# A change to a kernel

A Trainium2 kernel in raw Bass. Each change is traced through the code before it is run; then its result is given, and at the end why.

## The inputs

From the reference program:

~~~python
D_MODEL = 1024
BATCH = 1
SEQ = 256
DEPTH = 1
D_MIX = D_MODEL
D_CONV = D_MIX // 2
CONV_GROUPS = 8
D_GLA = D_MIX - D_CONV
GLA_HEADS = 4
HEAD_V = D_GLA // GLA_HEADS
HEAD_K = HEAD_V // 2
D_GLA_K = GLA_HEADS * HEAD_K
GATE_RANK = 16
GATE_NORMALIZER = 16.0
CHUNK = 64
D_FF = 2816
CONV_WIDTH = 3
EPS = 1e-6
SPLIT_SIZES = (D_CONV, D_CONV, D_CONV,
               D_GLA_K, D_GLA_K, D_GLA, D_GLA,
               GATE_RANK, GATE_RANK)
D_IN = sum(SPLIT_SIZES)
QBLK = 128
P_DIM = 256
MLA_HEADS = 8
Q_LORA = 256
KV_LORA = 128
NOPE_D = 64
ROPE_D = 32
V_D = 64
ROPE_THETA = 10000.0
ML_HEADS = 4
ML_HD = 128
ML_W = ML_HEADS * ML_HD
CONV_K = 4
MIX_W = MLA_HEADS * V_D + ML_W
IN_W = Q_LORA + KV_LORA + ROPE_D + ML_W + ML_W + ML_HEADS + ML_HEADS
N_GROUPS = 4
EXPERTS_PER_GROUP = 8
N_EXPERTS = N_GROUPS * EXPERTS_PER_GROUP
TOP_K = 2
D_EXPERT = 256
MOE_BLK = 128
_drawn_inputs = setup_inputs
def setup_inputs(seed=0):
    out = dict(first_inputs(seed))
    for name, value in second_inputs(seed + 1).items():
        if name != "x":
            out[name + "_2"] = value
    return out
def setup_inputs(seed=0):
    import zlib
    import numpy as np
    out = dict(_drawn_inputs(seed))
    spreads = {}
    factors = {'gate_bias_fwd': 2.871,
     'gate_bias_bwd': 2.804,
     'q_norm_g_2': 8.0,
     'kv_norm_g_2': 7.984,
     'conv_b_2': 3.882,
     'b_igate_2': 64.0,
     'mh_norm_g_2': 13.791,
     'ml_skip_2': 24.863,
     'b_router_group_2': 64.0,
     'b_router_expert_2': 42.057,
     'norm_ple_g_2': 64.0,
     'norm_ffn_g_2': 6.189}
    for name, (base, spread) in spreads.items():
        noise = np.random.default_rng([zlib.crc32(name.encode()), seed]).standard_normal(out[name].shape)
        drawn = base * np.exp(spread * noise) if base else spread * noise
        out[name] = jnp.asarray(drawn.astype(out[name].dtype))
    for name, factor in factors.items():
        out[name] = (out[name] * factor).astype(out[name].dtype)
    return out
~~~

## The kernel

This version passes the check below. Parts that the changes do not touch are left out, as marked.

~~~python
from contextlib import ExitStack
import numpy as np
import concourse.bass as bass
from concourse import mybir
F32 = mybir.dt.float32
F32R = mybir.dt.float32r
BF16 = mybir.dt.bfloat16
I32 = mybir.dt.int32
ALU = mybir.AluOpType
ACT = mybir.ActivationFunctionType
AX = mybir.AxisListType.X
P = 128
SEQ = 256
TB = SEQ // P
D = 1024
KD = D // P
# ... lines 17 to 19 left out
CH = 64
# ... lines 21 to 50 left out
def build(nc, a, out):
    with ExitStack() as ctx:
        sems = {}
        STEPS = {
# ... lines 55 to 61 stand in the diff
                         ("pw_done", 4), ("half_back", 1)),
            "act_mix1": (("lr_ready", 1), ("q_ready", 1), ("ln_ready", 1), ("k_ready", 1), ("v_ready", 2),
# ... lines 64 to 68 left out
                         ("floor_ready", 1), ("raw_ready", 3), ("wexp_ready", 1), ("raw_late", 3), ("wexp_late", 3),
                         ("mv_ready", 2), ("e_ready", 6), ("pT_ready", 1), ("ple_turned", 2)),
# ... lines 71 to 84 stand in the diff
                          ("pw_ready", 4)),
        }
        shared = {}
        for group, steps in STEPS.items():
            base = 0
            for step, count in steps:
                shared[step] = (group, base)
                base += count
        def at(name, n):
            return n + shared[name][1] if name in shared else n
        def sig(name):
            name = shared[name][0] if name in shared else name
            if name not in sems:
                sems[name] = ctx.enter_context(nc.semaphore(name))
            return sems[name]
        def sb(name, shape, dt=F32):
            return ctx.enter_context(nc.sbuf_tensor(name, shape, dt))
        ps = ctx.enter_context(nc.psum_tensor("ps", [P, 8, 512], F32))
        x_tok = sb("x_tok", [P, TB, D])
        hh_at = -(-nc.sbuf_base // 32) * 32
        hh = sb("hh", [P, 2 * TB * D])
        hn = hh[:, 0:TB * D].rearrange("p (b d) -> p b d", b=TB)
        hT = hh[:, TB * D:2 * TB * D].rearrange("p (k t) -> p k t", k=KD)
# ... lines 108 to 124 left out
        stat = sb("stat", [P, 64])
        small = sb("small", [P, 48])
        cw = sb("cw", [P, 132])[:]
        arena_at = -(-nc.sbuf_base // 32) * 32
        NAR = 19072 - (arena_at // 4 + 19072) % 8
        arena = sb("arena", [P, NAR])
# ... lines 131 to 133 left out
        def rounded(name, base, word, n):
            return nc.alloc_sbuf_tensor_at(name, [P, n], F32R, offset=base + 4 * word).ap()
# ... lines 136 to 140 left out
        off = [0]
        def take(n):
            o = off[0]
            off[0] += n
            assert off[0] <= NAR, off
            return arena[:, o:o + n]
        def v3(t, a_):
            return t.rearrange("p (a b) -> p a b", a=a_)
# ... lines 149 to 182 left out
        h1 = [v3(rounded("h1_high", junk_at, 0, 2 * D), KD), v3(rounded("h1_low", hh_at, 0, 2 * D), KD)]
        y1 = [v3(rounded("y1_high", arena_at, NAR - UNIT, 2 * D), KD), v3(rounded("y1_low", hh_at, 2 * D, 2 * D), KD)]
        off[0] = 0
        iot0 = take(SEQ + CAP + 1)
        iot = iot0[:, 1:]
        ustrict = take(P)
# ... lines 189 to 192 left out
        quarter = v3(take(32), 2)
        pos = take(2)
        off[0] += -off[0] % 8
# ... lines 196 to 204 stand in the diff
        PTOK = off[0] - 512
        frow3 = tmpP.rearrange("p a b c -> p (a b c)")[0:44, 0:3 * P].rearrange("r (t c) -> r t c", t=3)
        FRONT = NAR - 4 * UNIT
        assert off[0] <= FRONT
        off[0] = FRONT
# ... lines 210 to 213 left out
        KEEP = off[0]
        assert (arena_at // 4 + KEEP) % 8 == 0
        w_up_parts = rounded("w_up_parts", arena_at, KEEP, 8192).rearrange("p (c part k n) -> p c part k n", c=4, part=2, k=KD)
        w_up_hl = [w_up_parts[:, :, part] for part in range(2)]
        uact_hl = [v4(t, 2, 2) for t in split_pair("uact", arena_at, KEEP + 8192, 1024)]
        hT_hl = [v3(t, KD) for t in split_pair("hT", W_at, 0, 2048)]
# ... lines 220 to 222 left out
        off[0] = KEEP
        csq = take(256)
        nmax, rsum = (v3(take(16), TB) for _ in range(2))
        off[0] += 16
        off[0] += 208
# ... lines 228 to 237 left out
        kTa = v3(take(2048), A_HEADS)
        assert off[0] <= KEEP + UNIT
# ... lines 240 to 246 stand in the diff
        off[0] = KEEP + 2 * UNIT
        szT = v3(take(1024), 4)
# ... lines 249 to 251 left out
        assert off[0] <= NAR
        off[0] = FRONT
        qTa = v3(take(2048), A_HEADS)
        v2 = v4(take(TB * A_HEADS * (VD + 1)), TB, A_HEADS)
        gat = v3(take(3 * 256), 3)
        assert off[0] <= KEEP
# ... lines 258 to 262 left out
        SA = ((0, 0, 4, 4), (1, 0, 2, 6), (1, 2, 2, 7), (0, 4, 4, 5), (1, 4, 2, 0), (1, 6, 2, 1))
        ST = ((0, 0, 2), (0, 2, 2), (1, 0, 4), (0, 4, 2), (0, 6, 2), (1, 4, 4))
        ST_BANK = (3, 7, 0, 1, 3, 7)
        PV = ((0, 0, 4), (0, 1, 5), (1, 0, 6), (1, 1, 7))
# ... lines 267 to 285 left out
        off[0] = ROUTE
# ... lines 287 to 339 left out
        def par_c(name, i, n=1):
            c = col[name] + i
            return par[:, c:c + n]
# ... lines 343 to 384 left out
        OUT_PARTS = ((0, 0, 512, 5), (1, 0, 512, 7), (0, 512, 1024, 4), (1, 512, 768, 6), (1, 768, 1024, 0))
# ... lines 386 to 405 left out
        KV_AT = (((5, 0), (1, 0), (5, 256)), ((0, 0), (6, 0), (0, 256)))
# ... lines 407 to 410 left out
        def _(sp):
# ... lines 412 to 523 left out
            for b, half, name, count in ((0, 1, "out_half", 1), (0, 0, "out_half", 2), (1, 0, "out_ready", 1), (1, 1, "out_half", 3)):
                sp.wait_ge(sig(name), count)
                o = slice(512 * half, 512 * half + 512)
                sp.dma_start(out[0, b * P:(b + 1) * P, o], hn[:, b, o]).then_inc(sig("stored"), 16)
            sp.wait_ge(sig("stored"), 64)
        @block.gpsimd
        def _(pool):
# ... lines 531 to 542 left out
            pool.affine_select(out=mask2[:, 0, :], in_=mask2[:, 0, :], compare_op=ALU.is_ge, fill=0.0, base=0,
                               pattern=[[1, P]], channel_multiplier=-1).then_inc(sig("mask_cut"), 1)
            pool.affine_select(out=mask2[:, 1, :], in_=mask2[:, 1, :], compare_op=ALU.is_ge, fill=0.0, base=0,
                               pattern=[[-1, P]], channel_multiplier=1).then_inc(sig("mask_cut"), 1)
            pool.wait_ge(sig("mask_cut"), 2)
            pool.affine_select(out=mask2[:, :, 0:CH], in_=mask2[:, :, 0:CH], compare_op=ALU.is_ge, fill=0.0,
                               base=CH - 1, pattern=[[0, 2], [0, CH]], channel_multiplier=-1).then_inc(sig("mask_cut"), 1)
            pool.affine_select(out=mask2[:, :, CH:P], in_=mask2[:, :, CH:P], compare_op=ALU.is_ge, fill=0.0,
                               base=-CH, pattern=[[0, 2], [0, CH]], channel_multiplier=1).then_inc(sig("mask_cut"), 1)
            pool.wait_ge(sig("dense_high"), 1)
            pool.tensor_tensor(piece(panel_hl(0)[1], 0, 0), piece(panel(0), 0, 0),
                               piece(panel_hl(0)[0], 0, 0).bitcast(F32), ALU.subtract).then_inc(sig("q_low"), 1)
# ... lines 555 to 561 stand in the diff
            for i in range(ROPE // 2):
                inv = float(np.float32(1.0) / np.float32(np.float32(THETA) ** (np.float32(2 * i) / np.float32(ROPE))))
                pool.memset(invf[:, i:i + 1], inv).then_inc(sig("cleared2"), 1)
                n += 1
                pool.wait_ge(sig("cleared2"), n)
# ... lines 567 to 585 stand in the diff
            pool.memset(mrow[0:1, P:3 * P], NEG).then_inc(sig("mask_built"), 1)
            pool.wait_ge(sig("down_high"), 2 * (NPAIR - 1) + 1)
            pool.tensor_tensor(last_dn[1][0], DN[0][:, 0], last_dn[0][0].bitcast(F32), ALU.subtract).then_inc(sig("last_low"), 1)
            pool.wait_ge(sig("last_low"), at("last_low", 1))
            pool.wait_ge(sig("mlp_done"), 1)
            pool.memset(xmT[:, :, 0:3], 0.0).then_inc(sig("edges_ready"), 1)
# ... lines 592 to 598 stand in the diff
                o = (slice(None), slice(2 * q, 2 * q + 2))
                pool.wait_ge(sig("dense_high"), 32 + 8 + n + 1)
                pool.tensor_tensor(wo_low[h][o], PAN[4 + h][o], wo_part(h, q).bitcast(F32), ALU.subtract).then_inc(sig("dense_rest"), 1)
# ... lines 602 to 610 left out
            pool.tensor_tensor(xcT[:], xcT[:], par_c("ml_skip_2", 0, 4).unsqueeze(2).broadcast_to([P, 4, SEQ]), ALU.mult)                .then_inc(sig("gates_folded"), 1)
            pool.tensor_tensor(szT[:], szT[:], par_c("mh_norm_g_2", 0, 4).unsqueeze(2).broadcast_to([P, 4, SEQ]), ALU.mult)                .then_inc(sig("gates_folded"), 1)
# ... lines 613 to 622 left out
            for b in range(TB):
                pool.wait_ge(sig("std_ready"), 2 * 4 + b + 1)
                pool.tensor_scalar(stat[:, 16 + b:17 + b], stat[:, 16 + b:17 + b], EPS, None, ALU.add).then_inc(sig("step_clear"), 1)
                pool.wait_ge(sig("step_clear"), 4 + b)
                pool.tensor_tensor(stat[:, 18 + b:19 + b], stat[:, 16 + b:17 + b], minus_half, ALU.pow).then_inc(sig("rple_ready"), 1)
            for b in range(TB):
                pool.wait_ge(sig("sum_ready"), b + 1)
                pool.tensor_tensor(stat[:, 22 + b:23 + b], small[:, 38 + b:39 + b], minus_half, ALU.pow).then_inc(sig("ms_ready"), 1)
        @block.scalar
        def _(act):
# ... lines 633 to 650 left out
            def hand_over(r, b):
                n = 2 * r + b
                for h in range(2):
# ... lines 654 to 657 left out
                    act.activation(junk[:, 512 * h:512 * h + 512], ps[:, 4 + 2 * b + h, :], ACT.Square, scale=D ** -0.5,
                                   accum_out=stat[:, 60 + h:61 + h]).then_inc(sig("ysq_ready"), 1)
                if n == 3:
                    act.wait_ge(sig("am_done"), at("am_done", 1))
# ... lines 662 to 664 left out
                act.activation(stat[:, 42 + 4 * r + b:43 + 4 * r + b], stat[:, 40 + 4 * r + b:41 + 4 * r + b], ACT.Sqrt,
                               bias=stat[:, 61:62]).then_inc(sig("ystd_ready"), 1)
                c = 4 * (r + 1) + b
                for h in range(2):
                    act.wait_ge(sig("xh_ready"), 2 * n + h + 1)
                    act.activation(junk[:, 512 * h:512 * h + 512], x_tok[:, b, 512 * h:512 * h + 512], ACT.Square, scale=D ** -0.5,
                                   accum_out=stat[:, 62 + h:63 + h]).then_inc(sig("xhsq_ready"), 1)
                act.wait_ge(sig("xms_ready"), n + 1)
                act.wait_ge(sig("xhsq_ready"), 2 * n + 2)
                act.activation(stat[:, c + 2:c + 3], stat[:, c:c + 1], ACT.Sqrt, bias=stat[:, 63:64]).then_inc(sig("std_ready"), 1)
                act.wait_ge(sig("rstd_ready"), n + 1)
                act.mul(hn[:, b, 512:D], x_tok[:, b, 512:D], stat[:, c + 2:c + 3]).then_inc(sig("hn_half"), 1)
            def round_h(j):
                b, h = divmod(j, 2)
                act.wait_ge(sig("hT_ready"), 4 + j + 1)
                o = (slice(None), slice(4 * h, 4 * h + 4), slice(b * P, b * P + P))
                act.copy(hT_hl[0][o], hT[o]).then_inc(sig("hT_high"), 1)
# ... lines 682 to 911 left out
            def exp_scores(n):
                b, h, heads, bank = SA[n]
# ... lines 914 to 999 left out
            def turned_ple(j):
                b, h = divmod(j, 2)
                act.wait_ge(sig("hT_done"), 4 * 4 + TURN_ORDER.index(j) + 1)
# ... lines 1003 to 1006 left out
            def round_hp(j):
                b, h = divmod(j, 2)
                o = (slice(None), slice(4 * h, 4 * h + 4), slice(b * P, b * P + P))
                if j % 2:
                    act.wait_ge(sig("hT_ready"), 4 * 4 - 1 + TURN_ORDER.index(j) + 1)
                else:
                    act.wait_ge(sig("ple_turned"), at("ple_turned", j // 2 + 1))
                act.copy(hpT[0][o], hT[o]).then_inc(sig("y1_high"), 1)
            def gated(n):
                b, lo, hi, bank = OUT_PARTS[n]
                act.wait_ge(sig("rple_ready"), b + 1)
                act.wait_ge(sig("pg_done"), n + 1)
                act.activation(sgate[:, b, lo:hi], ps[:, bank, 0:hi - lo], ACT.Sigmoid, scale=stat[:, 18 + b:19 + b]).then_inc(sig("sgate_ready"), 1)
# ... lines 1020 to 1025 left out
            def squares_ple(b):
# ... lines 1027 to 1029 left out
                act.activation((junk[:], hn[:, 0, :])[b], x_tok[:, b, :], ACT.Square, scale=D ** -0.5,
                               accum_out=stat[:, 16 + b:17 + b]).then_inc(sig("std_ready"), 1)
            def scaled(b, half):
# ... lines 1033 to 1035 left out
                act.activation(hn[o], hn[o], ACT.Copy, scale=stat[:, 22 + b:23 + b]).then_inc(sig("out_half"), 1)
# ... lines 1037 to 1039 left out
            act.copy(x_tok[:, 1, 0:512], ps[:, 6, :]).then_inc(sig("xs_ready"), 1)
# ... lines 1041 to 1068 left out
        def _(dve):
# ... lines 1070 to 1073 left out
            def normed(b):
                std = stat[:, 2 + b:3 + b]
                dve.wait_ge(sig("std_ready"), b + 1)
                link(dve.reciprocal(std, std))
                dve.tensor_scalar(hn[:, b, :], x_tok[:, b, :], std, None, ALU.mult).then_inc(sig("hn_ready"), 1)
# ... lines 1079 to 1082 left out
            for j in range(4):
                b, h = divmod(j, 2)
                dve.wait_ge(sig("hT_done"), j + 1)
                dve.tensor_tensor(hT[:, 4 * h:4 * h + 4, b * P:(b + 1) * P], ps[:, j, :].rearrange("p (k t) -> p k t", k=4),
                                  par_c("norm_mix_pre", 4 * h, 4).unsqueeze(2).broadcast_to([P, 4, P]),
                                  ALU.mult).then_inc(sig("hT_ready"), 1)
# ... lines 1089 to 1094 stand in the diff
            def hand_over(r, gain):
                dve.wait_ge(sig("gbc_landed"), 16 * (r + 1))
                for b in range(TB):
                    n = 2 * r + b
                    dve.wait_ge(sig("y_done"), n + 1)
                    for h in (1, 0):
                        if h == 0:
                            dve.wait_ge(sig("ysq_ready"), 2 * n + 1)
                            dve.tensor_scalar(stat[:, 40 + 4 * r + b:41 + 4 * r + b], stat[:, 60:61], EPS, None,
                                              ALU.add).then_inc(sig("yms_ready"), 1)
# ... lines 1105 to 1111 stand in the diff
                    link(dve.reciprocal(ry, ry))
                    dve.wait_ge(sig("yg_ready"), 2 * n + 2)
                    for h in range(2):
                        o = (slice(None), b, slice(512 * h, 512 * h + 512))
                        dve.scalar_tensor_tensor(x_tok[o], hn[o], ry, x_tok[o], ALU.mult, ALU.add).then_inc(sig("xh_ready"), 1)
# ... lines 1117 to 1119 left out
                    dve.wait_ge(sig("xhsq_ready"), 2 * n + 1)
                    dve.tensor_scalar(stat[:, c:c + 1], stat[:, 62:63], EPS, None, ALU.add).then_inc(sig("xms_ready"), 1)
# ... lines 1122 to 1129 stand in the diff
                        for j in (2 * b, 2 * b + 1):
                            lower_h(j)
                if r == 1:
                    turn_out(r + 1, gain, 2)
                    turn_out(r + 1, gain, 3)
            def lower_h(j):
# ... lines 1136 to 1138 left out
                dve.tensor_tensor(hT_hl[1][o], hT[o], hT_hl[0][o].bitcast(F32), ALU.subtract).then_inc(sig("hT_low"), 1)
            for j in range(4):
# ... lines 1141 to 1143 left out
                dve.tensor_tensor(h1[1][o], hT[o], h1[0][o].bitcast(F32), ALU.subtract).then_inc(sig("h1_low"), 1)
            def remainder(n, chunks=range(4)):
                for c in chunks:
                    dve.wait_ge(sig("dense_high"), 4 * n + c + 1)
                    dve.tensor_tensor(piece(panel_hl(n)[1], n, c), piece(panel(n), n, c),
                                      piece(panel_hl(n)[0], n, c).bitcast(F32), ALU.subtract).then_inc(sig("dense_low"), 1)
# ... lines 1150 to 1159 left out
            for d, name in enumerate(("gate_bias_fwd", "gate_bias_bwd")):
                dve.wait_ge(sig("pre_done"), at("pre_done", d + 1))
                dve.tensor_tensor(v3(zz[:, d, :], 2), v3(ps[:, 4 + d, :], 2),
                                  par_c(name, 0, 2).unsqueeze(2).broadcast_to([P, 2, SEQ]), ALU.add).then_inc(sig("z_ready"), 1)
# ... lines 1164 to 1173 left out
            dve.tensor_tensor(v3(tmp[:, 0, :], 8), totf[:, 0:8].unsqueeze(2).broadcast_to([P, 8, CH]),
                              v3(cum[:, 0, :], 8), ALU.subtract).then_inc(sig("rest_half"), 1)
            link(dve.tensor_tensor(tmp[:, 1, :], cum[:, 1, :], la[:, 1, :], ALU.subtract))
            dve.tensor_tensor(v3(cum[:, 1, :], 8), totf[:, 8:16].unsqueeze(2).broadcast_to([P, 8, CH]),
                              v3(tmp[:, 1, :], 8), ALU.subtract).then_inc(sig("cum_ready"), 1)
# ... lines 1179 to 1205 left out
            for k in range(3):
                dve.wait_ge(sig("kv_done"), at("kv_done", 3))
                for d in range(2):
                    bank, o = KV_AT[d][k]
# ... lines 1210 to 1253 left out
            for b in range(TB):
                o = (slice(None), slice(4, 8), slice(b * P, b * P + P))
                dve.wait_ge(sig("y1_high"), b + 2)
                dve.tensor_tensor(y1[1][o], yT[o], y1[0][o].bitcast(F32), ALU.subtract).then_inc(sig("y1_low"), 1)
            remainder(7, (2, 3))
            def split_up(p, q, chunks=range(4)):
                for c in chunks:
                    i, g = divmod(c, 2)
                    dve.wait_ge(sig("up_high"), p * 4 + c + 1)
                    dve.tensor_tensor(w_up_hl[1][:, c], U[q][:, :, g, i * P:(i + 1) * P],
                                      w_up_hl[0][:, c].bitcast(F32), ALU.subtract).then_inc(sig("up_low"), 1)
            split_up(0, 0)
            hand_over(0, "norm_ffn_pre")
            def conv_mlp(p, q, h, more=True):
# ... lines 1268 to 1285 left out
                def lower_down(i):
                    dve.wait_ge(sig("down_high"), p * 2 + i + 1)
                    dve.tensor_tensor(w_dn_hl[1][:, i], DN[q][:, i], w_dn_hl[0][:, i].bitcast(F32),
                                      ALU.subtract).then_inc(sig("down_low"), 1)
# ... lines 1290 to 1313 left out
            for i in range(2):
# ... lines 1315 to 1327 left out
                if i == 0:
                    dve.wait_ge(sig("down_high"), p * 2 + 2)
                    dve.tensor_tensor(last_dn[1][1], DN[0][:, 1], last_dn[0][1].bitcast(F32), ALU.subtract).then_inc(sig("down_low"), 1)
                dve.wait_ge(sig("uact_ready"), p + 2 + i)
                dve.wait_ge(sig("uact_high"), p + 1 + i)
                dve.tensor_tensor(uact_hl[1][:, 0, i], uact[0][:, i], uact_hl[0][:, 0, i].bitcast(F32), ALU.subtract)\
                   .then_inc(sig("uact_low"), 1)
            hand_over(1, "norm_mix_g_2")
            for j in range(4):
# ... lines 1337 to 1339 left out
                dve.tensor_tensor(h1[1][o], hT[o], h1[0][o].bitcast(F32), ALU.subtract).then_inc(sig("hT_low"), 1)
            def lower_xm(c):
                o = (slice(None), slice(None), slice(c * P, c * P + P))
                dve.wait_ge(sig("dense_high"), 32 + c + 1)
                dve.tensor_tensor(xm_low[o], PAN[0][o], proj_high[:, c].bitcast(F32), ALU.subtract).then_inc(sig("dense_low"), 1)
            lower_xm(0)
            dve.wait_ge(sig("small_landed"), 16 * 8)
            dve.wait_ge(sig("const2"), 3)
            TWO_PI = 2 * np.pi
            HI = 6.28125
            LO = float(TWO_PI - HI)
            MAGIC = 12582912.0
            LIM = 3.1415925
            each = quarter.unsqueeze(1).broadcast_to([P, TB, 2, ROPE // 2])
            link(dve.tensor_copy(ptk, pos.bitcast(I32)))
            link(dve.tensor_tensor(ang, ptk.unsqueeze(2).unsqueeze(3).broadcast_to([P, TB, 2, ROPE // 2]),
                                   invf.unsqueeze(1).unsqueeze(1).broadcast_to([P, TB, 2, ROPE // 2]), ALU.mult))
            link(dve.scalar_tensor_tensor(turns, ang, float(1 / TWO_PI), each, ALU.mult, ALU.add))
            link(dve.tensor_scalar(turns, turns, MAGIC, MAGIC, ALU.add, ALU.subtract))
# ... lines 1359 to 1361 left out
            link(dve.tensor_scalar(arg, arg, LIM, -LIM, ALU.min, ALU.max))
            dve.sem_inc(sig("ang_ready"), 1)
            lower_xm(1)
            for b in range(TB):
                dve.wait_ge(sig("c_done"), at("c_done", b + 1))
                dve.tensor_tensor(ift[:, b, :], ps[:, 2 + b, QL + KVL + ROPE:QL + KVL + ROPE + 8], bif,
                                  ALU.add).then_inc(sig("gz_ready"), 1)
            lower_xm(2)
            lower_xm(3)
            dve.wait_ge(sig("cstd_ready"), at("cstd_ready", 1))
            link(dve.reciprocal(stat[:, 48:52], stat[:, 48:52]))
            for b in range(TB):
                for n, o in ((QL, 0), (KVL, QL)):
                    c = 48 + 2 * b + (o > 0)
                    dve.tensor_scalar(cn[:, b, o:o + n], ps[:, 2 + b, o:o + n], stat[:, c:c + 1], None,
                                      ALU.mult).then_inc(sig("cn_ready"), 1)
# ... lines 1378 to 1380 left out
            sin, cos = (sc[:, :, n:n + 1, :].broadcast_to([P] + half) for n in range(2))
# ... lines 1382 to 1384 left out
            for n, op in ((0, ALU.subtract), (1, ALU.add)):
                dve.tensor_tensor(krt.rearrange("p b (d n c) -> p b d n c", d=2, n=2)[:, :, :, n, :],
                                  kro[0][:, :, n:n + 1, :].broadcast_to([P] + half),
                                  kro[1][:, :, n:n + 1, :].broadcast_to([P] + half), op).then_inc(sig("gk_ready"), 1)
            tq = trig.rearrange("p b (d n c) -> p b d n c", d=2, n=2)
            dve.tensor_scalar(tq[:, :, 0], cos, A_SCALE, None, ALU.mult).then_inc(sig("gk_ready"), 1)
# ... lines 1391 to 1394 left out
            ins.then_inc(sig("gk_ready"), 1)
            dve.wait_ge(sig("gln_ready"), at("gln_ready", 1))
            dve.scalar_tensor_tensor(ift[:, :, 4:8], ift[:, :, 4:8], 0.0, flog, ALU.min, ALU.subtract).then_inc(sig("flog_ready"), 1)
            def lower_z(c):
                o = (slice(None), slice(None), slice(c * P, c * P + P))
                dve.wait_ge(sig("dense_high"), 32 + 4 + c + 1)
                dve.tensor_tensor(z_low[o], PAN[1][o], proj_high[:, c].bitcast(F32), ALU.subtract).then_inc(sig("dense_rest"), 1)
            lower_z(0)
            lower_z(1)
            gi, gz, gb = (gat[0:4, n, :] for n in range(3))
            for b in range(TB):
                dve.wait_ge(sig("cT_done"), at("cT_done", b + 1))
                dve.tensor_tensor(cT[:, :, b * P:(b + 1) * P], v3(ps[:, b, 0:384], 3),
                                  par_c("q_norm_g_2", 0, 3).unsqueeze(2).broadcast_to([P, 3, P]), ALU.mult)\
                   .then_inc(sig("cT_ready"), 1)
# ... lines 1410 to 1412 left out
            link(dve.tensor_tensor_scan(gb, onesr[0:4], gz, 0.0, ALU.mult, ALU.add))
# ... lines 1414 to 1419 stand in the diff
                raw, high, low = latent_piece(j)
                dve.wait_ge(sig("lat_high"), at("lat_high", j + 1))
                dve.tensor_tensor(low, raw, high.bitcast(F32), ALU.subtract).then_inc(sig("lat_low"), 1)
            def conv2(h, tap_done, done):
                dve.wait_ge(sig(tap_done), at(tap_done, h % 2 + 1))
                for tap in range(1, 4):
                    ins = dve.scalar_tensor_tensor(xcT[:, h, :], xmT[:, h, tap:tap + 256], par_c("conv_w_2", 4 * tap + h), xcT[:, h, :],
# ... lines 1427 to 1436 left out
            dve.wait_ge(sig("edges_ready"), 1)
# ... lines 1438 to 1441 left out
            dve.tensor_copy(ufl, ps[:, 6, 8:16]).then_inc(sig("ucol_ready"), 1)
# ... lines 1443 to 1477 left out
            def divide(h):
# ... lines 1479 to 1487 left out
                dve.tensor_tensor(hmt.rearrange("p b (h e) -> p b h e", h=4)[:, :, h, :], nd[:, :, 0:128],
                                  den.unsqueeze(2).broadcast_to([P, 2, P]), ALU.mult).then_inc(sig("hm_ready"), 1)
# ... lines 1490 to 1494 left out
            def attended(n):
                b, hq, bank = PV[n]
# ... lines 1497 to 1500 left out
                dve.tensor_tensor(v3(otok[:, b, 256 * hq:256 * hq + 256], 4), o[:, :, 0:VD],
                                  r.unsqueeze(2).broadcast_to([P, 4, VD]), ALU.mult).then_inc(sig("o_ready"), 1)
            def lower_out(n, k, b, src):
                o = (slice(None), slice(k, k + 4), slice(b * P, b * P + P))
                dve.wait_ge(sig("y1_high"), 3 + n + 1)
                dve.tensor_tensor(h1[1][o], src, h1[0][o].bitcast(F32), ALU.subtract).then_inc(sig("y1_low"), 1)
# ... lines 1507 to 1622 left out
            def lower_slots(half, n):
                bank, name = ((3, "ypa_ready"), (2, "ypb_ready"))[half]
# ... lines 1625 to 1686 left out
            def lower_hp(j):
# ... lines 1688 to 1690 left out
                dve.tensor_tensor(hpT[1][o], hT[o], hpT[0][o].bitcast(F32), ALU.subtract).then_inc(sig("y1_low"), 1)
            def lower_gate(n):
# ... lines 1693 to 1695 left out
                dve.tensor_tensor(wpg_low[h][o], wpg[h][o], wpg_high[h][o].bitcast(F32), ALU.subtract).then_inc(sig("dense_rest"), 1)
            def turned_ple(j):
                b, h = divmod(j, 2)
                dve.wait_ge(sig("hT_done"), 4 * 4 + TURN_ORDER.index(j) + 1)
                dve.tensor_tensor(hT[:, 4 * h:4 * h + 4, b * P:(b + 1) * P], v3(ps[:, TURN_BANK[j], :], 4),
                                  par_c("norm_ple_g_2", 4 * h, 4).unsqueeze(2).broadcast_to([P, 4, P]),
                                  ALU.mult).then_inc(sig("hT_ready"), 1)
            dve.wait_ge(sig("half_back"), at("half_back", rounds))
            for b in range(TB):
                dve.tensor_copy(x_tok[:, b, 512:D], ps[:, 5 + 2 * b, :]).then_inc(sig("x_ready"), 1)
# ... lines 1706 to 1709 left out
            dve.tensor_copy(x_tok[:, 0, 0:512], ps[:, 4, :]).then_inc(sig("x_ready"), 1)
# ... lines 1711 to 1724 left out
            def finished(n):
# ... lines 1726 to 1729 left out
                dve.tensor_tensor(x_tok[o], x_tok[o], sgate[o], ALU.add).then_inc(sig("xo_ready"), 1)
            def weighted(n):
# ... lines 1732 to 1734 left out
                dve.tensor_tensor(hn[o], x_tok[o], gbc[:, lo:hi], ALU.mult).then_inc(sig("weight_ready"), 1)
# ... lines 1736 to 1750 left out
            dve.tensor_scalar(hn[:, 1, 0:512], hn[:, 1, 0:512], stat[:, 23:24], None, ALU.mult).then_inc(sig("out_ready"), 1)
        @block.tensor
        def _(pe):
            def keep_busy(bank, n):
                for _ in range(n):
                    pe.matmul(ps[:, bank, :], zb[:, 0:P], zb[:], start=True, stop=True, skip_group_check=True)
            pe.wait_ge(sig("cleared"), 5)
            keep_busy(4, 6)
            pe.wait_ge(sig("ident_ready"), 1)
            pe.wait_ge(sig("rows_landed"), 16)
            pe.transpose(ps[:, 7, 0:NROW], prow[0:NROW, :], ident[0:NROW, 0:NROW]).then_inc(sig("par_done"), 1)
            keep_busy(4, 6)
            def turn_h(r, b, halves=range(2)):
# ... lines 1764 to 1774 stand in the diff
                pe.matmul(o, lhs[0], rhs[0], start=first, stop=False, skip_group_check=True)
                pe.matmul(o, lhs[0], rhs[1], start=False, stop=False, skip_group_check=True)
                return pe.matmul(o, lhs[1], rhs[0], start=False, stop=last_k, skip_group_check=True)
            def project_T(n, tile, bank, signal):
                for i in range(2):
                    pe.wait_ge(sig("dense_low"), 4 * n + tile + i + 1)
                    o = slice((tile + i) * P, (tile + i + 1) * P)
                    for k in range(KD):
                        w = [t[:, tile + i, k, :] if n == 0 else t[:, k, o] for t in panel_hl(n)]
                        last = product(ps[:, bank, 256 * i:256 * i + 256], w,
                                       [t[:, k, :] for t in h1], k == 0, k == KD - 1)
                last.then_inc(sig(signal), 1)
            for j in range(4):
                b, h = divmod(j, 2)
                pe.wait_ge(sig("hn_ready"), b + 1)
                for k in range(4):
                    last = pe.transpose(ps[:, j, k * P:(k + 1) * P], hn[:, b, (4 * h + k) * P:(4 * h + k + 1) * P], ident[:])
                last.then_inc(sig("hT_done"), 1)
# ... lines 1793 to 1798 left out
            for b in range(TB):
                for k in range(KD):
                    if k % 4 == 0:
                        pe.wait_ge(sig("hT_ready"), 2 * b + k // 4 + 1)
# ... lines 1803 to 1850 left out
            for k in range(3):
                for d in range(2):
                    c = (k, 3 - k)[d]
                    b, r = c // 2, 64 * (c % 2)
                    bank, o = KV_AT[d][k]
# ... lines 1856 to 1991 left out
            def down_last(b, i):
                pe.wait_ge(sig("uact_low"), NPAIR + i)
                if i == 0:
                    pe.wait_ge(sig("last_low"), at("last_low", 1))
# ... lines 1996 to 2013 left out
            last.then_inc(sig("am_done"), 1)
            pe.wait_ge(sig("y_done"), 4)
# ... lines 2016 to 2033 stand in the diff
            def tiles(low, banks, ready, base, signals, behind, between):
                for h in range(2):
                    for i in range(2):
                        c = 2 * h + i
                        pe.wait_ge(sig(ready), base + c + 1)
# ... lines 2039 to 2045 left out
            tiles(xm_low, (6, 7), "dense_low", 32, ("xm_done", "xm_done"), 0, compressed_done)
            pe.wait_ge(sig("cn_ready"), at("cn_ready", 4))
            for b in range(TB):
                for k in range(3):
                    last = pe.transpose(ps[:, b, k * P:(k + 1) * P], cn[:, b, k * P:(k + 1) * P], ident[:])
                last.then_inc(sig("cT_done"), 1)
            pe.wait_ge(sig("gk_ready"), at("gk_ready", 4))
# ... lines 2053 to 2058 left out
                    last = pe.transpose(ps[0:4, 5, 256 * n + b * P:256 * n + (b + 1) * P], ift[:, b, 4 * n:4 * n + 4], ident[:])
            last.then_inc(sig("turned_done"), 1)
# ... lines 2061 to 2068 stand in the diff
                pe.wait_ge(sig("gates_ready"), at("gates_ready", 1))
                pe.wait_ge(sig("xm_ready"), at("xm_ready", 2))
                for n, row in ((0, 0), (1, 2)):
                    for b in range(TB):
                        o = 8 * n + 4 * b
                        last = pe.transpose(ps[:, 6, o:o + 4], gat[0:4, row, b * P:(b + 1) * P], ident[0:4, 0:4])
                last.then_inc(sig("gT_done"), 1)
                spread_max(0)
            tiles(z_low, (2, 3), "dense_rest", 0, ("z2_done", "z2_late"), 2, turn_gates)
# ... lines 2078 to 2080 left out
            pe.wait_ge(sig("ct_low"), at("ct_low", 1))
            for hp in range(4):
                if hp % 2 == 0:
                    pe.wait_ge(sig("lat_low"), at("lat_low", hp // 2 + 1))
# ... lines 2085 to 2092 left out
            pe.wait_ge(sig("lat_low"), at("lat_low", 3))
            for i in range(2):
                pe.wait_ge(sig(("ucol_ready", "gi_ready")[i]), at(("ucol_ready", "gi_ready")[i], 1))
# ... lines 2096 to 2117 left out
            def scores(n):
                b, h, heads, bank = SA[n]
# ... lines 2120 to 2169 left out
            def attend(n):
                b, hq, bank = PV[n]
# ... lines 2172 to 2343 left out
            def down_half(n, g, j, fs=range(2)):
                half, bank = ((1, 2), (0, 3))[j]
# ... lines 2346 to 2489 left out
~~~

## The check

Each version is built for the chip and then run in the instruction-level simulator with its race detector on. The run must end, and the outputs must be finite and agree with the reference within bounds. A version can fail by a data race, a semaphore race, a deadlock, NaN or inf, wrong values, a read of memory that it has not written, or a refusal by the build. The simulator fills memory that was never written with NaN and refuses most reads of bytes that still belong to an earlier tile.

## Change 1, to the kernel above

~~~diff
--- before.py
+++ after.py
@@ -55,7 +55,7 @@
             "pe_mix1": (("par_done", 1), ("turned_par", 1), ("lr_done", 1), ("q_done", 1), ("pre_done", 2), ("k_done", 1), ("v_done", 2), ("gc_done", 2),
                         ("scores_done", 4), ("kot_done", 2), ("gv_done", 2), ("kv_done", 3), ("gb_done", 2),
                         ("o_done", 2), ("go_done", 2), ("onT_done", 2), ("u_done", 3), ("u_turned", 1)),
-            "pe_mix2": (("am_done", 1), ("c_done", 2), ("xm_done", 2), ("cT_done", 2), ("turned_done", 1), ("z2_done", 1),
+            "pe_mix2": (("am_done", 1), ("turn_first", 2), ("c_done", 2), ("xm_done", 2), ("cT_done", 2), ("turned_done", 1), ("z2_done", 1),
                         ("gT_done", 1), ("negM_done", 1), ("z2_late", 1), ("negM_late", 1), ("qa_done", 4), ("ka_done", 2), ("v2_done", 2),
                         ("mq_done", 2), ("sa_done", 3), ("sa_late", 3), ("mv_done", 2)),
             "pe_route": (("oT_done", 2), ("hmT_done", 2), ("pT_done", 1), ("y2_done", 1), ("y2_half", 1), ("y2_late", 1), ("logits_done", 2), ("rank_done", 1),
@@ -71,14 +71,14 @@
             "dve_mix1": (("params_out", 3), ("z_ready", 2), ("rest_half", 1), ("cum_ready", 1), ("qk_ready", 6), ("PT_ready", 4),
                          ("m_ready", 2), ("conv_a", 9), ("ya_ready", 1), ("oms_ready", 1), ("on_ready", 2),
                          ("yb_ready", 2)),
-            "dve_mix2": (("gz_ready", 2), ("cn_ready", 4), ("gk_ready", 4), ("cT_ready", 2),
-                         ("gates_ready", 1), ("ct_low", 1), ("lat_low", 3), ("conv2_done", 2), ("ucol_ready", 1),
+            "dve_mix2": (("hn_first", 1), ("hT_first", 2), ("gz_ready", 2), ("cn_ready", 4), ("gk_ready", 4), ("cT_ready", 2),
+                         ("gates_ready", 1), ("split_high", 1), ("split_low", 1), ("ct_low", 1), ("lat_low", 3), ("conv2_done", 2), ("ucol_ready", 1),
                          ("conv2_late", 2), ("qr_ready", 2), ("qr_late", 2),
                          ("max_ready", 6)),
             "landed_root": (("q0_landed", 16), ("uq_landed", 32)),
             "landed_root2": (("q1_landed", 16), ("wqk_landed", 16), ("wm_landed", 16)),
             "pool_root": (("q_low", 1),),
-            "pool_low": (("const2", 5), ("last_low", 1)),
+            "pool_low": (("const2", 9), ("last_low", 1)),
             "landed_late": (("xm_landed", 16), ("last_landed", 16)),
             "landed_later": (("zw_landed", 16), ("gate_landed", 16)),
             "dve_route": (("hmn_ready", 8), ("ym_ready", 2), ("sel_ready", 2), ("msub_ready", 1), ("first_count", 1), ("gsub_ready", 1),
@@ -196,9 +196,11 @@
         cwp = [take(12) for _ in range(2)]
         bns = v3(take(48), 8)
         ROUTE = off[0]
-        sel4 = v3(take(512), 4)
+        sel4 = v3(rounded("sel4", arena_at, off[0], 512), 4)
+        off[0] += 512
         cmask = take(256)
         onesr = take(256)
+        picked = v3(arena[:, ROUTE + 512:ROUTE + 1024], 4)
         off[0] += 144
         counts = take(P).bitcast(BF16)
         ptok = v3(take(512), 2)
@@ -240,7 +242,10 @@
         off[0] = KEEP + UNIT
         cT = v3(take(768), 3)
         xmT = v3(take(4 * 259), 4)
-        off[0] += 512
+        off[0] += 4
+        assert (arena_at // 4 + off[0]) % 8 == 0
+        maxima = rounded("maxima", arena_at, off[0], 256)
+        off[0] += 508
         am = v3(take(512), M_HEADS)
         vext = take(2 * 4 * 129).rearrange("p (b h e) -> p b h e", b=2, h=4)
         assert off[0] <= KEEP + 2 * UNIT
@@ -555,7 +560,7 @@
             pool.wait_ge(sig("q_low"), 1)
             pool.wait_ge(sig("x_ready"), 2)
             n = 0
-            for t, v in ((sel4, 0.0), (cmask, 0.0), (ustrict, 1.0), (onesr[0:4], 1.0), (quarter[:, 0, :], 0.0), (quarter[:, 1, :], 0.25)):
+            for t, v in ((sel4.bitcast(F32), 0.0), (picked, 0.0), (ustrict, 1.0), (quarter[:, 0, :], 0.0), (quarter[:, 1, :], 0.25)):
                 pool.memset(t, v).then_inc(sig("cleared2"), 1)
                 n += 1
                 pool.wait_ge(sig("cleared2"), n)
@@ -567,19 +572,26 @@
             pool.iota(iot0, pattern=[[1, SEQ + CAP + 1]], base=0, channel_multiplier=0,
                       allow_small_or_imprecise_dtypes=True).then_inc(sig("cleared2"), 1)
             pool.wait_ge(sig("cleared2"), n + 1)
-            pool.affine_select(out=sel4[0:4], in_=sel4[0:4], compare_op=ALU.not_equal, fill=-1.0, base=0,
+            pool.affine_select(out=picked[0:4], in_=picked[0:4], compare_op=ALU.not_equal, fill=-1.0, base=0,
                                pattern=[[-1, 4], [0, P]], channel_multiplier=1).then_inc(sig("const2"), 1)
             pool.wait_ge(sig("const2"), 1)
+            pool.tensor_copy(sel4[0:4], picked[0:4]).then_inc(sig("const2"), 1)
+            pool.tensor_copy(sel4[32:36], picked[0:4]).then_inc(sig("const2"), 1)
+            pool.wait_ge(sig("const2"), 3)
+            pool.memset(cmask, 0.0).then_inc(sig("const2"), 1)
+            pool.wait_ge(sig("const2"), 4)
+            pool.memset(onesr[0:4], 1.0).then_inc(sig("const2"), 1)
+            pool.wait_ge(sig("const2"), 5)
             pool.affine_select(out=cmask[:, 0:P], in_=cmask[:, 0:P], compare_op=ALU.is_ge, fill=NEG, base=0,
                                pattern=[[1, P]], channel_multiplier=-1).then_inc(sig("const2"), 1)
-            pool.wait_ge(sig("const2"), 2)
+            pool.wait_ge(sig("const2"), 6)
             pool.affine_select(out=ustrict, in_=ustrict, compare_op=ALU.is_gt, fill=0.0, base=0,
                                pattern=[[1, P]], channel_multiplier=-1).then_inc(sig("const2"), 1)
-            pool.wait_ge(sig("const2"), 3)
+            pool.wait_ge(sig("const2"), 7)
             pool.tensor_copy(counts[:, 0:P], ustrict).then_inc(sig("const2"), 1)
-            pool.wait_ge(sig("const2"), 4)
+            pool.wait_ge(sig("const2"), 8)
             pool.memset(counts[:, P:2 * P], 1.0).then_inc(sig("const2"), 1)
-            pool.wait_ge(sig("const2"), 5)
+            pool.wait_ge(sig("const2"), 9)
             pool.wait_ge(sig("up_low"), (NPAIR - 1) * 4)
             pool.memset(mrow[0:1, 0:CH], 1.0).then_inc(sig("mask_built"), 1)
             pool.memset(mrow[0:1, CH:P], 0.0).then_inc(sig("mask_built"), 1)
@@ -592,7 +604,8 @@
             pool.wait_ge(sig("edges_ready"), 1)
             pool.memset(vext[:, :, :, 128:129], 1.0).then_inc(sig("edges_ready"), 1)
             pool.memset(v2[:, :, :, VD:VD + 1], 1.0).then_inc(sig("edges_ready"), 1)
-            pool.wait_ge(sig("edges_ready"), 3)
+            pool.memset(maxima.bitcast(F32), 0.0).then_inc(sig("edges_ready"), 1)
+            pool.wait_ge(sig("edges_ready"), 4)
             pool.wait_ge(sig("conv2_late"), at("conv2_late", 2))
             def lower_wo(n):
                 h, q = WO_PARTS[n]
@@ -1089,6 +1102,14 @@
             def turn_out(r, gain, j):
                 b, h = divmod(j, 2)
                 bank = (j, j + 2 * b)[r == 2]
+                if r == 2 and h == 0:
+                    dve.wait_ge(sig("turn_first"), at("turn_first", b + 1))
+                    dve.tensor_tensor(hT[:, 0:2, b * P:(b + 1) * P], v3(ps[:, bank, 0:256], 2),
+                                      par_c(gain, 0, 2).unsqueeze(2).broadcast_to([P, 2, P]), ALU.mult).then_inc(sig("hT_first"), 1)
+                    dve.wait_ge(sig("hT_done"), 4 * r + j + 1)
+                    dve.tensor_tensor(hT[:, 2:4, b * P:(b + 1) * P], v3(ps[:, bank, 256:512], 2),
+                                      par_c(gain, 2, 2).unsqueeze(2).broadcast_to([P, 2, P]), ALU.mult).then_inc(sig("hT_ready"), 1)
+                    return
                 dve.wait_ge(sig("hT_done"), 4 * r + j + 1)
                 dve.tensor_tensor(hT[:, 4 * h:4 * h + 4, b * P:(b + 1) * P], v3(ps[:, bank, :], 4),
                                   par_c(gain, 4 * h, 4).unsqueeze(2).broadcast_to([P, 4, P]), ALU.mult).then_inc(sig("hT_ready"), 1)
@@ -1105,7 +1126,6 @@
                         dve.tensor_tensor(hn[:, b, 512 * h:512 * h + 512], ps[:, 4 + 2 * b + h, :], gbc[:, 512 * h:512 * h + 512],
                                           ALU.mult).then_inc(sig("yg_ready"), 1)
                         if h == 1 and b == 1 and r == 1:
-                            turn_out(r + 1, gain, 0)
                             turn_out(r + 1, gain, 1)
                     ry = stat[:, 42 + 4 * r + b:43 + 4 * r + b]
                     dve.wait_ge(sig("ystd_ready"), n + 1)
@@ -1122,8 +1142,15 @@
                     dve.wait_ge(sig("std_ready"), 2 * (r + 1) + b + 1)
                     dve.reciprocal(stat[:, c + 2:c + 3], stat[:, c + 2:c + 3]).then_inc(sig("rstd_ready"), 1)
                     dve.wait_ge(sig("rstd_ready"), n + 1)
-                    dve.tensor_scalar(hn[:, b, 0:512], x_tok[:, b, 0:512], stat[:, c + 2:c + 3], None,
-                                      ALU.mult).then_inc(sig("hn_ready"), 1)
+                    if n == 2:
+                        dve.tensor_scalar(hn[:, 0, 0:256], x_tok[:, 0, 0:256], stat[:, c + 2:c + 3], None,
+                                          ALU.mult).then_inc(sig("hn_first"), 1)
+                        dve.tensor_scalar(hn[:, 0, 256:512], x_tok[:, 0, 256:512], stat[:, c + 2:c + 3], None,
+                                          ALU.mult).then_inc(sig("hn_ready"), 1)
+                        turn_out(r + 1, gain, 0)
+                    else:
+                        dve.tensor_scalar(hn[:, b, 0:512], x_tok[:, b, 0:512], stat[:, c + 2:c + 3], None,
+                                          ALU.mult).then_inc(sig("hn_ready"), 1)
                     if r == 0:
                         for j in (2 * b, 2 * b + 1):
                             turn_out(r + 1, gain, j)
@@ -1414,6 +1441,10 @@
             link(dve.tensor_tensor(gi, gi, gb, ALU.subtract))
             link(dve.tensor_tensor_scan(gz, onesr[0:4], gi, 0.0, ALU.mult, ALU.max))
             dve.tensor_tensor(gb, gb, gz, ALU.add).then_inc(sig("gates_ready"), 1)
+            dve.wait_ge(sig("edges_ready"), 4)
+            dve.tensor_copy(maxima[0:4], gz).then_inc(sig("split_high"), 1)
+            dve.wait_ge(sig("split_high"), at("split_high", 1))
+            dve.tensor_tensor(maxima[32:36], gz, maxima[0:4].bitcast(F32), ALU.subtract).then_inc(sig("split_low"), 1)
             dve.wait_ge(sig("ct_high"), at("ct_high", 1))
             dve.tensor_tensor(cT_hl[1], cT, cT_hl[0].bitcast(F32), ALU.subtract).then_inc(sig("ct_low"), 1)
             for j in range(3):
@@ -1764,11 +1795,16 @@
                 for h in halves:
                     j = 2 * b + h
                     bank = (j, j + 2 * b)[r == 2]
-                    if h == 0:
+                    if h == 1:
+                        pe.wait_ge(sig("hn_half"), 2 * (r - 1) + b + 1)
+                    elif r == 2 and b == 0:
+                        pe.wait_ge(sig("hn_first"), at("hn_first", 1))
+                    else:
                         pe.wait_ge(sig("hn_ready"), 2 * r + b + 1)
-                    else:
-                        pe.wait_ge(sig("hn_half"), 2 * (r - 1) + b + 1)
                     for k in range(4):
+                        if r == 2 and h == 0 and k == 2:
+                            last.then_inc(sig("turn_first"), 1)
+                            pe.wait_ge(sig("hn_ready"), 2 * r + b + 1)
                         last = pe.transpose(ps[:, bank, k * P:(k + 1) * P], hn[:, b, (4 * h + k) * P:(4 * h + k + 1) * P], ident[:])
                     last.then_inc(sig("hT_done"), 1)
             def product(o, lhs, rhs, first, last_k):
@@ -2016,18 +2052,19 @@
             pe.sem_inc(sig("mlp_done"), 2)
             pe.wait_ge(sig("a2_landed"), 16)
             turn_h(2, 0)
-            keep_busy(2, 1)
             for b in range(TB):
                 for k in range(KD):
-                    if k % 4 == 0:
+                    if k == 0:
+                        pe.wait_ge(sig("hT_first"), at("hT_first", b + 1))
+                    elif k % 2 == 0 and k < 6:
                         pe.wait_ge(sig("hT_ready"), 4 * 2 + 2 * b + k // 4 + 1)
                     if b == 1 and k == 0:
                         pe.wait_ge(sig("am_ready"), at("am_ready", 1))
                     last = pe.matmul(ps[:, 2 + b, 0:424], hT[:, k, b * P:(b + 1) * P], wA[:, k, :],
                                      start=(k == 0), stop=(k == KD - 1))
-                    if b == 0 and k >= 6:
-                        turn_h(2, 1, (k - 6,))
                 last.then_inc(sig("c_done"), 1)
+                if b == 0:
+                    turn_h(2, 1)
             def compressed_done():
                 pe.wait_ge(sig("c_done"), at("c_done", 2))
                 pe.sem_inc(sig("a2_used"), 1)
@@ -2061,8 +2098,9 @@
             def spread_max(n):
                 if n == 1:
                     pe.wait_ge(sig("krope_spread"), at("krope_spread", 2))
+                pe.wait_ge(sig("split_low"), at("split_low", 1))
                 for i in range(2):
-                    last = pe.matmul(ps[:, (7, 4)[n], 256 * i:256 * i + 256], sel4[0:4, 2 * n + i, :], gat[0:4, 1, :],
+                    last = pe.matmul(ps[:, (7, 4)[n], 256 * i:256 * i + 256], sel4[0:36, 2 * n + i, :], maxima[0:36, :],
                                      start=True, stop=True)
                 last.then_inc(sig(("negM_done", "negM_late")[n]), 1)
             def turn_gates():
~~~

### Trace

1. Hunks in the diff's order.
 - `pe_mix2` gains `turn_first` (2) between `am_done` and `c_done`.
 - `dve_mix2` gains `hn_first`, `hT_first`, `split_high`, `split_low`. `const2` grows from 5 to 9.
 - `sel4` becomes an F32R view. `picked` aliases `cmask` and `onesr`.
 - `maxima` (256 words, F32R) sits in the old 512-word gap after `xmT`.
 - Pool clears `sel4` and `picked`, copies the selector to partitions 0:4 and 32:36, then sets `cmask` and `onesr`. `edges_ready` rises to 4.
 - DVE `turn_out` for r=2, h=0 is cut into two halves and signals `hT_first`. `turn_out` for j=0 moves to n=2, and `hn` of block 0 is written in two pieces.
 - DVE splits `gz` into `maxima[0:4]` and `maxima[32:36]`.
 - PE `turn_h` signals `turn_first` before k=2. In the compressed projection `turn_h(2, 1)` moves behind `c_done` of b=0, and `keep_busy(2, 1)` goes.
 - `spread_max` contracts over 36 partitions.

2. Layout of `sel4`: 512 words, with `off` advanced by 512, so `cmask` still starts at ROUTE+512 and `onesr` at ROUTE+768. `picked` covers ROUTE+512 to ROUTE+1024, exactly those two. Is `picked` overwritten before it is copied? Pool waits `const2` 3 (the select and both copies) before `memset(cmask)`, and 4 before `memset(onesr[0:4])`. The 32:36 copy reads partitions of a different Q7 core from the one that writes it, and `wait_ge(sig("const2"), 1)` orders it behind the select. The clears are ordered by `cleared2`. This is sound.

3. Does DVE read `onesr` too early, given that it waits only `const2` 3 and `onesr` is now the fifth increment? `last_low` shares the pool group with base 9, so `at("last_low", 1)` is 10. PE in `down_last` waits for 10 before the last down products, and DVE waits `y_done` 4 in `hand_over(1)` before any scan. All nine `const2` increments come before that, so the order exists through PE.

4. `maxima`: 768 + 4·259 = 1804, plus 4 is 1808, a multiple of 8. 4 + 508 = 512, so `am` does not move. Pool zeroes all 128 partitions as the fourth `edges_ready`. DVE waits 4, writes 0:4, waits `split_high`, then writes 32:36. PE waits `split_low`. Rows 4:32 hold zeros in both `maxima` and `sel4`. The two SBUF inputs of the subtraction both start at partition 0, so they share a quadrant. No unwritten row is read.

5. `dve_mix2` bases: `hn_first` 0, `hT_first` 1, `gz_ready` 3. The DVE issue order is `hn_first` (1), `hT_first` for j=0 (2), `hT_first` for j=2 (3), then `gz_ready`. `split_high` and `split_low` follow `gates_ready` and precede `ct_low`, as in the table. This group agrees.

6. DVE order of the turns: n=2 gives `hn_first`, then `hn_ready` 5, then `turn_out(2, gain, 0)`. That waits `turn_first` 1 and `hT_done` 9. PE in `turn_h(2, 0)` needs `hn_first` and `hn_ready` 5, both already issued, so there is no cycle. At n=3 `turn_out(…, 1)` runs, and after the loop j=2 and j=3. `hT_ready` thus counts 9, 10, 11, 12 in order, and PE's waits of 9 (k=2) and 10 (k=4) match them for b=0.

7. The PE group needs the same comparison. Bases of `pe_mix2`: `am_done` 0, `turn_first` 1, `c_done` 3. The waits are therefore `at("turn_first", 1)` = 2, `at("turn_first", 2)` = 3, `at("c_done", 1)` = 4 and `at("c_done", 2)` = 5. PE's issue order in the new code:
 - `am_done`: value 1.
 - `turn_h(2, 0)`, before k=2 of h=0: `turn_first`, value 2.
 - Compressed loop, b=0, after k=7: `last.then_inc(sig("c_done"), 1)`, value 3.
 - `if b == 0: turn_h(2, 1)`: `turn_first`, value 4.
 - b=1, after k=7: `c_done`, value 5.
 The table assumes both `turn_first` steps before the first `c_done`. The program gives first, `c_done`, second.

8. Who is hurt? DVE in `turn_out(2, gain, 2)` (b=1) executes `dve.wait_ge(sig("turn_first"), at("turn_first", b + 1))`, a wait for 3. The first `c_done` supplies that 3, before the transposes of block 1 are issued. DVE then reads `ps[:, bank, 0:256]` with bank = 2 + 2·1 = 4, and writes `hT[:, 0:2, 128:256]`.

9. Does some other wait order that read behind PE's transposes into bank 4? Before it, DVE has waited for `y_done` 4, `ysq_ready`, `xhsq_ready`, `std_ready`, `hT_done` 9 and 10 and its own `rstd_ready`. `hT_done` 10 belongs to `turn_h(2, 0)`. `hT_done` 11 is waited for only after the offending read. PE in turn needs `hn_ready` 6, which DVE issues before the read and which says nothing about the read. So the transposes for k=0 and k=1 of b=1 write bank 4 columns 0:256 with nothing ordering them against DVE's read of the same columns. The k=2 and k=3 transposes share that bank as well, and the Trainium skill's PSUM page makes one bank and quadrant touched by two engines at once a collision.

10. Could this count as a semaphore race instead? All increments of this group come from PE in program order, and matmuls complete in order, so the value 3 always has one origin. The wait is deterministically too early rather than ambiguous. The `c_done` waits of 4 and 5 are met after their own steps.

11. If the run continued, DVE could take old `y` values from bank 4, left by the down projection, into `hT`. `hT_first` would then release PE onto wrong columns. That comes after the unordered access.

12. Weighing: the selector, `maxima` and the DVE counts hold up. The misplaced `turn_first` inside `pe_mix2` leaves a PE write and a DVE read of PSUM bank 4 unordered on every schedule. The forecast is a data race reported there, ahead of any comparison of values.

Verdict before the run: it fails with a data race (chance of passing: 4 in 100).

### Result

The version failed with a data race.

~~~text
PsumBankConflict: PSUM bank conflict (core 0): DVE READ(ps) and the earlier PE WRITE(ps) both use PSUM bank 0, partitions 0-31, and nothing orders them: the earlier instruction is PE instruction #2096 and engine DVE is only synchronized with PE instructions through #2094.
Prior Instruction I-5228 :  PE Matmult out=[dt.float32@ps_set+384:[[4096, 128], [1, 128]]] in=[dt.float32@ident_set:[[128, 128], [1, 128]], dt.float32@hh_set+384:[[4096, 128], [1, 128]]] start_tensor_calc=True stop_tensor_calc=True is_transpose=True tile_size=(128, 128) tile_position=(0, 0)  update:S[hT_done]++1
Current Instruction I-2237 : DVE TensorTensor wait:S[pe_mix2]>=2 out=[dt.float32@hh_set+2048:[[4096, 128], [256, 2], [1, 128]]] in=[dt.float32@ps_set:[[4096, 128], [1, 256]], dt.float32@par_set+33:[[128, 128], [1, 2], [0, 128]]] op=AluOpType.mult  update:S[dve_mix2]++1
~~~

## Trying a fix

The DVE line of the message is `turn_out(2, gain, 0)`: it waits `pe_mix2` >= 2, `turn_first` 1, and reads bank 0. The PE line is the k=3 transpose, `ps` column 384, two instructions behind #2094, which carries that signal. `turn_first` is set on k=1, and k=2 and k=3 still write bank 0 during the read. Disjoint columns do not help; step 9 saw this only in bank 4. A repair can give the early pair its own bank. Bank 2 serves block 0, as the removed `keep_busy(2, 1)` wrote there; bank 0 serves block 1, as `hT_ready` 9 has freed it. Bank 3 is likely held until `am_ready`. The count slip of step 7 remains: in a table shared with `c_done` the second `turn_first` must not stand ahead of the first `c_done`; here both go behind `u_turned` in `pe_mix1`.

~~~diff
--- before.py
+++ after.py
@@ -55,6 +55,6 @@
             "pe_mix1": (("par_done", 1), ("turned_par", 1), ("lr_done", 1), ("q_done", 1), ("pre_done", 2), ("k_done", 1), ("v_done", 2), ("gc_done", 2),
                         ("scores_done", 4), ("kot_done", 2), ("gv_done", 2), ("kv_done", 3), ("gb_done", 2),
-                        ("o_done", 2), ("go_done", 2), ("onT_done", 2), ("u_done", 3), ("u_turned", 1)),
-            "pe_mix2": (("am_done", 1), ("turn_first", 2), ("c_done", 2), ("xm_done", 2), ("cT_done", 2), ("turned_done", 1), ("z2_done", 1),
+                         ("o_done", 2), ("go_done", 2), ("onT_done", 2), ("u_done", 3), ("u_turned", 1), ("turn_first", 2)),
+            "pe_mix2": (("am_done", 1), ("c_done", 2), ("xm_done", 2), ("cT_done", 2), ("turned_done", 1), ("z2_done", 1),
                         ("gT_done", 1), ("negM_done", 1), ("z2_late", 1), ("negM_late", 1), ("qa_done", 4), ("ka_done", 2), ("v2_done", 2),
                         ("mq_done", 2), ("sa_done", 3), ("sa_late", 3), ("mv_done", 2)),
@@ -1105,5 +1105,5 @@
                 if r == 2 and h == 0:
                     dve.wait_ge(sig("turn_first"), at("turn_first", b + 1))
-                    dve.tensor_tensor(hT[:, 0:2, b * P:(b + 1) * P], v3(ps[:, bank, 0:256], 2),
+                    dve.tensor_tensor(hT[:, 0:2, b * P:(b + 1) * P], v3(ps[:, (2, 0)[b], 0:256], 2),
                                       par_c(gain, 0, 2).unsqueeze(2).broadcast_to([P, 2, P]), ALU.mult).then_inc(sig("hT_first"), 1)
                     dve.wait_ge(sig("hT_done"), 4 * r + j + 1)
@@ -1806,5 +1806,6 @@
                             last.then_inc(sig("turn_first"), 1)
                             pe.wait_ge(sig("hn_ready"), 2 * r + b + 1)
-                        last = pe.transpose(ps[:, bank, k * P:(k + 1) * P], hn[:, b, (4 * h + k) * P:(4 * h + k + 1) * P], ident[:])
+                        into = (2, 0)[b] if r == 2 and h == 0 and k < 2 else bank
+                        last = pe.transpose(ps[:, into, k * P:(k + 1) * P], hn[:, b, (4 * h + k) * P:(4 * h + k + 1) * P], ident[:])
                     last.then_inc(sig("hT_done"), 1)
             def product(o, lhs, rhs, first, last_k):
~~~

The early reads now touch banks 2 and 0 while PE writes banks 0 and 4. PE rewrites bank 2 only after `hT_first` 1, and bank 0 only after `hT_first` 2. Appending to `pe_mix1` moves no other base and needs no new semaphore, and `c_done` regains its counts. Risks are a left-out reader of bank 2, a `pe_mix1` step issued later than its table suggests, and a fault of the enlarged `edges_ready` or `const2` counts hidden so far. The first two look unlikely. Chance of passing: 77 in 100.

The patched version passed the check.

The run bears out both moves together; the misplaced count was never run alone, and the patched version was not run on a chip. The patch cures the fault and keeps the early half turn; it gives up nothing the change set out to do. Calling bank 2 free rests on left-out lines. "bank 0 only after `hT_first` 2" holds only for what follows block 1's early read: block 1's early pair is written there before it, after `hT_ready` 9.

## Why change 1 failed

The PSUM page names bank × quadrant as the unit that two engines must not share, whichever columns they touch. Before change 1, DVE waited for `hT_done`, raised after all four transposes of a half, so no write to that bank was left. The count slip has its own rule: steps that share a semaphore must stand in its table in the order in which the engine issues them. A chip could be harmed: by the PSUM page a TensorE write meeting a VectorE read in one bank × quadrant raises `PSUM_COLLISION`, and colliding reads mostly return wrong data.

The trace in hindsight. The forecast of a data race was right, but it was reached by another cause: steps 7 to 9 blame the b=1 wait for 3 on bank 4, while the message names bank 0 and the b=0 wait for 2. Step 12 is false in "The forecast is a data race reported there": the first conflict is on bank 0, before b=1 is turned. Step 6 followed the same b=0 turn only for cycles and counts, never for the bank. Step 9 did state the shared-bank rule for k=2 and k=3, but only at b=1.

The misplaced `turn_first` (table values 2, 3; program values 2, 4) is a real second fault by the code, though no run reported it. The patched version lacks it: with `turn_first` in `pe_mix1`, the two `c_done` steps of `pe_mix2` give 2 and 3 in table and program alike. Step 3 rests on left-out lines for how `down_last` reaches `y_done`. Step 2 is false in "The 32:36 copy reads partitions of a different Q7 core from the one that writes it": in a Pool compute instruction the cores are counted from the operand's start partition, so the same core serves `picked[0:4]` and `sel4[32:36]`; the wait on `const2` 1 orders the copy behind the select either way.

To carry over. When a semaphore is raised part-way through a series of PE writes so that DVE can start early, check which bank the remaining writes use: disjoint columns of one PSUM bank and quadrant still conflict. Check it at the first trip as well as at later ones.
